# A change to a kernel

A Trainium2 kernel in raw Bass. Each change is traced through the code before it is run; then its result is given, and at the end why.

## The inputs

From the reference program:

~~~python
D_MODEL = 1024
BATCH = 1
SEQ = 1024
DEPTH = 1
DEC_BATCH = 1
DEC_SEQ = 32
PAST_LEN = 256
CHUNK = 64
N_META = 16
HEAD_DIM = 64
A_HEADS = 8
A_KV_HEADS = 2
A_GROUP = A_HEADS // A_KV_HEADS
A_WINDOW = 128
A_WIN_CHUNKS = A_WINDOW // CHUNK
B_HEADS = 8
SB_BLOCK = 128
ROPE_THETA = 10000.0
N_GROUPS = 4
EXPERTS_PER_GROUP = 8
N_EXPERTS = N_GROUPS * EXPERTS_PER_GROUP
TOP_K = 2
D_EXPERT = 512
MOE_BLOCK = 128
LN_EPS = 1e-5
NEG_INF = -1e30
ALPHA = (2 * DEPTH) ** 0.25
BETA_INIT = (8 * DEPTH) ** -0.25
A_Q = A_HEADS * HEAD_DIM
A_KV = A_KV_HEADS * HEAD_DIM
B_W = B_HEADS * HEAD_DIM
OFF_QA = 0
OFF_KA = OFF_QA + A_Q
OFF_VA = OFF_KA + A_KV
OFF_QB = OFF_VA + A_KV
OFF_KB = OFF_QB + B_W
OFF_VB = OFF_KB + B_W
OFF_GA = OFF_VB + B_W
OFF_GB = OFF_GA + D_MODEL
IN_W = OFF_GB + D_MODEL
kernel_name = 'hybrid_swa_sink_stickbreak_hmoe_stream'
~~~

The reference program's inputs, by name, type and shape:

~~~text
x_prompt: float32 [1, 1024, 1024]
x_sample: float32 [1, 32, 1024]
cache_a_k: float32 [1, 1, 128, 2, 64]
cache_a_v: float32 [1, 1, 128, 2, 64]
cache_b_k: float32 [1, 1, 256, 8, 64]
cache_b_v: float32 [1, 1, 256, 8, 64]
meta_tokens: float32 [16, 1024]
w_in: float32 [1, 1024, 4352]
attn_sinks: float32 [1, 8]
w_oa: float32 [1, 512, 1024]
w_ob: float32 [1, 512, 1024]
w_out: float32 [1, 1024, 1024]
ln1_g: float32 [1, 1024]
ln1_b: float32 [1, 1024]
w_router_group: float32 [1, 1024, 4]
b_router_group: float32 [1, 4]
w_router_expert: float32 [1, 1024, 32]
b_router_expert: float32 [1, 32]
w_gate: float32 [1, 32, 1024, 512]
w_up: float32 [1, 32, 1024, 512]
w_down: float32 [1, 32, 512, 1024]
ln2_g: float32 [1, 1024]
ln2_b: float32 [1, 1024]
~~~

## The kernel

This version passes the check below. Parts that the changes do not touch are left out, as marked.

~~~python
from contextlib import ExitStack
import concourse.bass as bass
from concourse import mybir
ALU = mybir.AluOpType
ACT = mybir.ActivationFunctionType
AX = mybir.AxisListType
F32 = mybir.dt.float32
F32R = mybir.dt.float32r
I32 = mybir.dt.int32
U32 = mybir.dt.uint32
P = 128
D = 1024
SEQ, DEC, META, PAST = 1024, 32, 16, 256
TOK = SEQ + DEC + META
LIVE = SEQ + DEC
SAM, MET = SEQ, SEQ + DEC
KD = D // P
HD = 64
NH = 8
PAIRS = NH // 2
NT = SEQ // P
AWIN = 128
NE, NG, EPG = 32, 4, 8
DE = 512
MAXBLK = NE + 2 * LIVE // P
# ... lines 26 to 28 left out
SCALE = HD ** -0.5
ZCAP = 40.0
C_QA, C_KA, C_VA, C_QB, C_KB, C_VB = 0, 4, 5, 6, 10, 14
NCH = 18
NROPE = C_VA
TCUT = (0, 358, 716, 1072)
TW = LIVE // 3
BAND = META + 2 * P
AKEYS = DEC + AWIN + META
# ... lines 38 to 45 stand in the diff
NUNIT = len(UNITS)
UPP = NUNIT // PAIRS
BW = META + 3 * P
SKEYS = META + PAST + DEC
def width(n):
    return SKEYS if n == NUNIT else P * (UNITS[n][3] - UNITS[n][2]) + (META if UNITS[n][2] == 0 else 0)
# ... lines 52 to 73 left out
K_BAND = 7 * P
# ... lines 75 to 81 left out
def build(nc, io):
    with ExitStack() as ctx:
# ... lines 84 to 89 left out
        class Region:
            def __init__(self, base):
                self.at = base
            def take(self, name, shape, dt=F32):
                n = 4
                for k in shape[1:]:
                    n *= k
                t = nc.alloc_sbuf_tensor_at(name, shape, dt, offset=self.at)
                self.at += (n + 31) // 32 * 32
                assert self.at <= limit, (name, self.at, limit)
                return t
            def split(self, name, shape):
                hi = self.take(name + "_hi", shape, F32R)
                raw = nc.alloc_sbuf_tensor_at(name + "_raw", shape, F32, offset=self.at)
                return raw, hi, self.take(name + "_lo", shape, F32R)
        ps = ctx.enter_context(nc.psum_tensor("ps", [P, 8, 512], F32))
        keep = Region((nc.sbuf_base + 31) // 32 * 32)
        const = keep.take("const", [P, K_N])
        ident, ntri, nones, sup, ones, blkmask, rot = (const[:, k:k + P] for k in range(0, 7 * P, P))
        amask = const[:, K_BAND:K_BAND + BAND]
        zero = const[:, K_BAND:K_BAND + 1]
        smask = const[0:DEC, K_SMASK:K_SMASK + NH * DEC]
        iota = const[:, K_IOTA:K_IOTA + MAXBLK + 1]
        sinks = keep.take("sinks", [P, NH])
        sinks_s = keep.take("sinks_s", [P, 2])
        base = keep.at
        r = Region(base)
        xraw, xh, xl = r.split("xT", [P, KD, TOK])
        U = r.take("U", [P, NCH, TOK])
# ... lines 119 to 144 stand in the diff
        assert a_keys.at <= work - (NCH - C_QB) * TOK * 4
        r = Region(work)
        qh = r.take("qh", [P, SEQ], F32R)
        ql = r.take("ql", [P, SEQ], F32R)
        vn = [r.take(f"vn{n}", [P, NT, P]) for n in range(2)]
        vall_m = r.take("vall_m", [META, PAIRS, P])
        vall_s = r.take("vall_s", [DEC, PAIRS, P])
# ... lines 152 to 250 left out
        def s(name):
            if name not in sems:
                sems[name] = sem(name)
            return sems[name]
# ... lines 255 to 259 left out
        def halves(t):
            return t.rearrange("p (a c) -> p a c", a=2)
        def as_f32(t):
            return t.bitcast(F32)
        @block.sync
        def _(sp):
# ... lines 266 to 272 stand in the diff
            sp.dma_start(sinks[:], io["sinks"].partition_broadcast(P)).then_inc(s("const_in"), 16)
            for g in range(2):
                for h in range(4):
# ... lines 276 to 295 stand in the diff
            sp.dma_start(cv_b[:], io["cv_b"]).then_inc(s("cache_in"), 16)
            sp.wait_ge(s("b_turn"), TURN_OF_V[0] + 1)
            sp.dma_start(ck_b[:], io["ck_b"]).then_inc(s("cache_in"), 16)
            sp.wait_ge(s("s_out"), 2)
            for n in range(3):
                sp.dma_start(graw[n][:], io["w_mix"][0, n]).then_inc(s(f"g_in{n}"), 16)
            with sp.Fori(1, KD) as i:
# ... lines 303 to 308 left out
            sp.wait_ge(s("m_out"), 3 * KD + 1)
            for k in range(KD):
                sp.dma_start(oraw[:, k, :], io["w_out"][k]).then_inc(s(f"k_in{k}"), 16)
                if k == 0:
                    for n in range(2):
                        sp.dma_start(xn[n][:], io["x_nat"][P * n:P * n + P, :]).then_inc(s(f"xn_in{n}"), 16)
                    for dst, src in ((g1, "ln1_g"), (b1, "ln1_b"), (g2, "ln2_g"), (b2, "ln2_b"), (rbias, "b_r")):
                        sp.dma_start(dst[:], io[src].partition_broadcast(P)).then_inc(s("ln_in"), 16)
                    sp.dma_start(wr[:], io["w_r"]).then_inc(s("ln_in"), 16)
            sp.wait_ge(s("zeros"), 1)
            sp.dma_start(tok_table.rearrange("(p c) o -> p (c o)", p=P), zeros_i[:]).then_inc(s("stored"), 16)
# ... lines 320 to 346 left out
            for t in range(NTL):
                M = rows_of(t)
                sp.wait_ge(s("out_done"), t + 1)
                sp.dma_start(io["y"][P * t:P * t + M, :], on[t % 2][0:M, :]).then_inc(s(f"y_out{t % 2}"), 16)
            sp.wait_ge(s("stored"), 16 * 5)
            sp.wait_ge(s("y_out0"), 16 * ((NTL + 1) // 2))
# ... lines 353 to 442 stand in the diff
                for g in range(2):
                    last = pe.transpose(a_block(2 * nb + g)[0:META, :], e[:, g, 0:META], ident)
# ... lines 445 to 451 stand in the diff
                    pe.transpose(a_block(g), e[:, g, DEC:DEC + AWIN], ident)
                    pe.transpose(a_block(2 + g)[0:META, :], e[:, g, DEC + AWIN:AKEYS], ident)
                    last = pe.transpose(a_block(4 + g)[0:DEC, :], e[:, g, 0:DEC], ident)
                last.then_inc(s("a_turn"), 1)
# ... lines 456 to 498 stand in the diff
                last = pe.transpose(ps[0:DEC, 7, P * p:P * p + P], U[:, C_VB + p, SAM:MET], ident)
            last.then_inc(s("b_vsmall"), 1)
            def b_block(k):
                return ps[:, 4 + k // 4, P * (k % 4):P * (k % 4) + P]
            def b_scores(n):
                p, i, lo, hi = UNITS[n]
                W, k0 = width(n), META + P * lo if lo else 0
# ... lines 506 to 511 left out
                for q, k in ((qh, kh), (ql, kh), (qh, kl)):
                    for a in range(2):
                        rows = slice(HD * a, HD * a + HD)
                        last = pe.matmul(ps[:, 2 * (n % 2) + a, 0:W], q[rows, P * i:P * i + P], k[rows, k0:k0 + W],
                                         start=q is qh and k is kh, stop=k is kl and not opens(n),
                                         skip_group_check=True)
                if opens(n):
                    for a in range(2):
                        last = pe.matmul(ps[:, 2 * (n % 2) + a, W - P:W], mask_r[:], ident_r[:], start=False, stop=True,
                                         skip_group_check=True)
# ... lines 522 to 539 left out
            def b_values(n):
# ... lines 541 to 549 left out
                for t in range(hi - lo + (lo == 0)):
                    for a in range(2):
                        rows = slice(HD * a, HD * a + HD)
                        x = wt[n % 2][:, P * (2 * t + a):P * (2 * t + a) + P]
                        meta = t == hi - lo
                        last = pe.matmul(ps[rows, 6 + tile % 2, 0:P],
                                         vall_m[:, p, rows] if meta else vn[p % 2][:, lo + t, rows],
                                         x[0:META, :] if meta else x, start=opens(n) and t == 0, stop=meta,
                                         skip_group_check=True)
                last.then_inc(s("b_pv"), 1)
            def s_scores():
# ... lines 561 to 564 left out
                for a in range(2):
                    rows = slice(HD * a, HD * a + HD)
# ... lines 567 to 589 left out
            def s_values():
# ... lines 591 to 593 left out
                for a in range(2):
                    rows = slice(HD * a, HD * a + HD)
                    for m in range(PAIRS):
                        h = 2 * m + a
                        o = ps[rows, 6 + a, DEC * m:DEC * m + DEC]
                        for k, v in enumerate((cv_b[:, 0, HD * h:HD * h + HD], cv_b[:, 1, HD * h:HD * h + HD],
                                               vall_m[:, m, rows], vall_s[:, m, rows])):
                            at = P * (4 * a + k) + DEC * m
# ... lines 602 to 622 left out
            def mix_thirds(i, odd):
                for j in range(3):
                    bank = 4 * ((odd + j) % 2)
                    cols = slice(TW * j, TW * j + TW)
                    for n in range(3):
# ... lines 628 to 633 left out
                        for k in range(KD):
# ... lines 635 to 637 left out
                            else:
# ... lines 639 to 641 left out
                                first, end = k % 4 == 0, k % 4 == 3
# ... lines 643 to 762 left out
            nb = pe.value_load(last_blk[0:1, NE - 1:NE], min_val=NE - 1, max_val=MAXBLK - 1) + 1
            with pe.Fori(1, nb) as b:
                e = pe.value_load(blk_i[0:1, 0, bass.ds(b, 1)], min_val=0, max_val=NE - 1)
                block_mm(b, e, False)
        @block.scalar
        def _(act):
            act.preload_act_table_set("natural_log_exp_and_others")
            for k in range(KD):
                act.wait_ge(s(f"k_in{k}"), 16)
                act.activation(xh[:, k, :], xraw[:, k, :], ACT.Copy).then_inc(s("x_hi"), 1)
# ... lines 773 to 828 stand in the diff
            def stage_kq(p):
                act.activation(kh[:, 0:META], U[:, C_KB + p, MET:TOK], ACT.Copy).then_inc(s("b_hikq"), 1)
                act.activation(kh[:, META:META + SEQ], U[:, C_KB + p, 0:SEQ], ACT.Copy).then_inc(s("b_hikq"), 1)
                act.activation(qh[:], U[:, C_QB + p, 0:SEQ], ACT.Copy, scale=SCALE).then_inc(s("b_hikq"), 1)
            def weigh(n):
                W, z = width(n), ps[:, 2 * (n % 2):2 * (n % 2) + 2, 0:width(n)]
# ... lines 835 to 837 left out
                act.activation(keep_b[n % 2][:, :, 0:W], z, ACT.Sigmoid, scale=-1.0).then_inc(s("b_keep"), 1)
                if n >= 3:
                    act.wait_ge(s("b_turn"), TURN_OF_W[n - 3] + 1)
                act.activation(wgt[n % 3][:, :, 0:W], z, ACT.Sigmoid).then_inc(s("b_sig"), 1)
            def turned(k):
                return ps[:, 4:6, :].rearrange("p b c -> p (b c)")[:, 0:P * k]
            def drain_turn(n):
# ... lines 845 to 849 left out
                act.activation(wt[n % 2][:, 0:P * k], turned(k), ACT.Copy).then_inc(s("b_turned"), 1)
# ... lines 851 to 876 left out
            for a in range(2):
                rows = slice(HD * a, HD * a + HD)
# ... lines 879 to 930 left out
            def route_exp(t):
                M = rows_of(t)
                act.wait_ge(s("r_nmax"), t + 1)
                act.activation(col(M, 4, 0, 4), col(M, 0, 0, 4), ACT.Exp, bias=col(M, 3, 0, 1),
                               accum_out=col(M, 5, 0, 1)).then_inc(s("r_exp"), 1)
# ... lines 936 to 1015 left out
            nb = act.value_load(last_blk[0:1, NE - 1:NE], min_val=NE - 1, max_val=MAXBLK - 1) + 1
            drain_y(nb)
# ... lines 1018 to 1028 left out
        def _(dve):
            steps = [0]
            def link(ins):
                steps[0] += 1
                ins.then_inc(s("dve_step"), 1)
                dve.wait_ge(s("dve_step"), steps[0])
            dve.memset(ropet[0][:, 0:1], 0.0).then_inc(s("rope_sin"), 1)
            for k in range(KD):
                dve.wait_ge(s("x_hi"), k + 1)
                dve.tensor_tensor(xl[:, k, :], xraw[:, k, :], as_f32(xh[:, k, :]), ALU.subtract
                                  ).then_inc(s("x_split"), 1)
                if k < 2:
# ... lines 1041 to 1118 stand in the diff
                dve.wait_ge(s("b_hikq"), 3 * p + 1)
                dve.tensor_tensor(kl[:, 0:META], U[:, C_KB + p, MET:TOK], as_f32(kh[:, 0:META]), ALU.subtract
                                  ).then_inc(s("b_lokq"), 1)
                dve.wait_ge(s("b_hikq"), 3 * p + 2)
                dve.tensor_tensor(kl[:, META:META + SEQ], U[:, C_KB + p, 0:SEQ], as_f32(kh[:, META:META + SEQ]),
                                  ALU.subtract).then_inc(s("b_lokq"), 1)
                dve.wait_ge(s("b_hikq"), 3 * p + 3)
                dve.scalar_tensor_tensor(out=ql[:], in0=U[:, C_QB + p, 0:SEQ], scalar=SCALE,
                                         in1=as_f32(qh[:]), op0=ALU.mult, op1=ALU.subtract
                                         ).then_inc(s("b_lokq"), 1)
            def sticks(n):
                W, x = width(n), left[n % 2]
# ... lines 1131 to 1133 left out
                if not opens(n):
                    dve.wait_ge(s("b_scan"), 2 * n)
                    first = BW - width(n - 1)
# ... lines 1137 to 1147 left out
                dve.tensor_tensor(w, w, x[:, :, BW + 1 - W:BW + 1], ALU.mult).then_inc(s("b_w"), 1)
            def drain_of(n):
# ... lines 1150 to 1152 left out
                dve.tensor_copy(U[:, C_QB + p, P * i:P * i + P], ps[:, 6 + tile % 2, 0:P]).then_inc(s("b_out"), 1)
# ... lines 1154 to 1168 left out
            def mix_of(i, odd, last):
                for j in range(3):
                    bank = (odd + j) % 2
# ... lines 1172 to 1391 left out
            def shift2(t):
# ... lines 1393 to 1396 left out
                dve.tensor_tensor(on[n][0:M, :], yg[t % YB][0][0:M, :], b2[0:M, :], ALU.add).then_inc(s("out_done"), 1)
            for t in range(NTL):
# ... lines 1399 to 1401 left out
                link(dve.scalar_tensor_tensor(out=f, in0=yg[n][1][0:M, :], scalar=prow[0:M, t, 1:2], in1=f,
                                              op0=ALU.mult, op1=ALU.add))
                link(dve.scalar_tensor_tensor(out=f, in0=hkeep[0:M, t, :], scalar=ALPHA, in1=f, op0=ALU.mult,
                                              op1=ALU.add))
                stats(NTL + t, M, f)
                if t:
                    shift2(t - 1)
            shift2(NTL - 1)
# ... lines 1410 to 1417 stand in the diff
                pool.tensor_tensor(qal[i % 2][:], U[:, C_QA:C_QA + 4, P * i:P * i + P], as_f32(qah[i % 2][:]),
                                   ALU.subtract).then_inc(s("a_qlo"), 1)
            pool.wait_ge(s("a_out"), NUA + 1)
            for dst, src in ((ident_r, ident), (mask_r, blkmask)):
                last = pool.tensor_copy(dst[:], src)
# ... lines 1423 to 1427 left out
            pool.wait_ge(s("stored"), 16 * 5)
            def rstd(n, M):
# ... lines 1430 to 1434 left out
                pool.tensor_tensor(v[:, 5:6], v[:, 3:4], v[:, 4:5], ALU.mult).then_inc(s("rstd"), 1)
            def gain(n, x, g):
                pool.wait_ge(s("normed"), n + 1)
                pool.tensor_tensor(x, x, g, ALU.mult).then_inc(s("gained"), 1)
# ... lines 1439 to 1445 left out
            for t in range(NTL):
# ... lines 1447 to 1451 left out
                pool.tensor_tensor(h, h, b1[0:M, :], ALU.add).then_inc(s("h_done"), 1)
# ... lines 1453 to 1499 left out
            nb = pool.value_load(last_blk[0:1, NE - 1:NE], min_val=NE - 1, max_val=MAXBLK - 1) + 1
# ... lines 1501 to 1520 left out
def constants(np):
    i = np.arange(P)
    rot = np.zeros((P, P), np.float32)
# ... lines 1524 to 1542 left out
def lay_out(np, x):
    a = {k: np.asarray(v) for k, v in x.items()}
    const, cos, sin = constants(np)
# ... lines 1546 to 1583 left out
    io = {k: nc.dram_tensor(k, v.shape, mybir.dt.from_np(v.dtype), kind="ExternalInput").ap()
          for k, v in arrays.items()}
    for k, shape in _OUTS.items():
        io[k] = nc.dram_tensor(k, shape, F32, kind="ExternalOutput").ap()
# ... lines 1588 to 1596 left out
~~~

## The check

Each version is built for the chip and then run in the instruction-level simulator with its race detector on. The run must end, and the outputs must be finite and agree with the reference within bounds. A version can fail by a data race, a semaphore race, a deadlock, NaN or inf, wrong values, a read of memory that it has not written, or a refusal by the build. The simulator fills memory that was never written with NaN and refuses most reads of bytes that still belong to an earlier tile.

## Change 1, to the kernel above

~~~diff
--- before.py
+++ after.py
@@ -38,8 +38,16 @@
 NUA = NT * PAIRS
 def a_width(n):
     return AKEYS if n == NUA else BAND - (P if n < PAIRS else 0)
-def a_slot(n):
-    return slice(2 * (n % 2), 2 * (n % 2) + 2)
+CHUNKS = [C_VA, C_KA, *range(C_QA, C_KA), *range(C_QB, NCH)]
+FIRST = 6
+ROPED = CHUNKS[1:FIRST]
+AHEAD = 3
+assert 3 * (NCH - FIRST) == NUA + 1 + AHEAD
+Z_A, TURN_A, OUT_A, FILL = 3, 1, 0, 5
+def rope_bank(r, j):
+    return (6 if r < NROPE - 1 else Z_A) + j % 2
+def fill_bank(k, j):
+    return FILL + j if k >= FIRST else 3 * (k % 2) + j
 PIECES = [[(0, 1)], [(0, 2)], [(0, 3)], [(2, 4), (0, 2)], [(2, 5), (0, 2)], [(3, 6), (0, 3)],
           [(4, 7), (2, 4), (0, 2)], [(5, 8), (2, 5), (0, 2)]]
 UNITS = [(p, i, lo, hi) for p in range(PAIRS) for i in range(NT) for lo, hi in PIECES[i]]
@@ -119,26 +127,26 @@
         work = r.at
         r = Region(work)
         wraw, whi, wlo = zip(*[r.split(f"win{n}", [P, KD, P]) for n in range(2)])
+        kah = r.take("kah", [P, NT - 1, BAND], F32R)
+        kal = r.take("kal", [P, NT - 1, BAND], F32R)
+        van = r.take("van", [P, NT, P])
+        van_m = r.take("van_m", [META, P])
+        van_s = r.take("van_s", [DEC, P])
+        ck_a = r.take("ck_a", [P, AWIN])
+        cv_a = r.take("cv_a", [P, P])
+        rope_at = r.at
         cos = r.take("cos", [P, TOK])
         sin = r.take("sin", [P, TOK])
         ropet = [r.take(f"ropet{n}", [P, 360]) for n in range(3)]
-        r = Region(work)
-        van = r.take("van", [P, NT, P])
-        van_m = r.take("van_m", [META, P])
-        van_s = r.take("van_s", [DEC, P])
-        kah = r.take("kah", [P, NT - 1, BAND], F32R)
-        kal = r.take("kal", [P, NT - 1, BAND], F32R)
+        r = Region(rope_at)
         qah = [r.take(f"qah{n}", [P, 4, P], F32R) for n in range(2)]
         qal = [r.take(f"qal{n}", [P, 4, P], F32R) for n in range(2)]
         qas_s = r.take("qas_s", [P, 4, DEC])
-        ident_a = r.take("ident_a", [P, P], F32R)
-        mask_a = r.take("mask_a", [P, 2 * P], F32R)
-        sink8 = r.take("sink8", [P, NH + 2])
-        prob = [r.take(f"prob{n}", [P, 2, BAND + 1]) for n in range(3)]
-        pts = [r.take(f"pts{n}", [P, 6 * P]) for n in range(2)]
-        stat = [r.take(f"stat{n}", [P, 4, 2]) for n in range(3)]
-        ck_a = r.take("ck_a", [P, AWIN])
-        cv_a = r.take("cv_a", [P, P])
+        prob = [r.take(f"prob{n}", [P, 2, BAND]) for n in range(2)]
+        pts = r.take("pts", [P, 6 * P])
+        stat = [r.take(f"stat{n}", [P, 5, 2]) for n in range(2)]
+        rden = r.take("rden", [P, 2])
+        nsink = r.take("nsink", [P, NH + 2])
         a_keys = Region(work - (NCH - C_KA) * TOK * 4)
         kh = a_keys.take("kh", [P, META + SEQ], F32R)
         kl = a_keys.take("kl", [P, META + SEQ], F32R)
@@ -266,7 +274,7 @@
             for k in range(KD):
                 sp.dma_start(xraw[:, k, :], io["xT"][:, k, :]).then_inc(s(f"k_in{k}"), 16)
                 if k < 2:
-                    sp.dma_start(wraw[k][:], io["w_u"][k]).then_inc(s(f"w_in{k}"), 16)
+                    sp.dma_start(wraw[k][:], io["w_u"][CHUNKS[k]]).then_inc(s(f"w_in{k}"), 16)
             sp.dma_start(const[:], io["const"]).then_inc(s("const_in"), 16)
             sp.dma_start(cos[:], io["cos"]).then_inc(s("const_in"), 16)
             sp.dma_start(sin[:], io["sin"]).then_inc(s("const_in"), 16)
@@ -276,20 +284,20 @@
                     sp.dma_start(sinks_s[DEC * h:DEC * h + DEC, g:g + 1],
                                  io["sinks"][4 * g + h:4 * g + h + 1].partition_broadcast(DEC)
                                  ).then_inc(s("const_in"), 16)
-            with sp.Fori(1, NCH // 2) as i:
-                for n in range(2):
-                    sp.wait_ge(s("u_mm"), 2 * (i - 1) + (n + 1))
-                    sp.dma_start(wraw[n][:], io["w_u"][bass.ds(2 * i + n, 1)].rearrange("a p k c -> (a p) k c")
-                                 ).then_inc(s(f"w_in{n}"), 16)
-            sp.wait_ge(s("u_out"), NCH)
-            sp.dma_start(io["vat"], U[:, C_VA, SEQ - AWIN:MET]).then_inc(s("stored"), 16)
+            for k in range(2, NCH):
+                sp.wait_ge(s("u_mm"), 3 * (k - 1))
+                sp.dma_start(wraw[k % 2][:], io["w_u"][CHUNKS[k]]).then_inc(s(f"w_in{k % 2}"), 16)
+                if k == FIRST + 1:
+                    sp.wait_ge(s("u_out"), 3)
+                    sp.dma_start(io["vat"], U[:, C_VA, SEQ - AWIN:MET]).then_inc(s("stored"), 16)
+                    sp.wait_ge(s("rope_done"), 3)
+                    sp.dma_start(io["kat"], U[:, C_KA, SEQ - AWIN:MET]).then_inc(s("stored"), 16)
+                    sp.dma_start(ck_a[:], io["ck_a"]).then_inc(s("cache_in"), 16)
+                    sp.dma_start(cv_a[:], io["cv_a"]).then_inc(s("cache_in"), 16)
+            sp.wait_ge(s("u_out"), 3 * NCH)
             sp.dma_start(io["kvb"], U[:, C_KB:NCH, 0:MET]).then_inc(s("stored"), 16)
-            sp.wait_ge(s("rope_done"), 3 * NROPE)
-            sp.dma_start(io["kat"], U[:, C_KA, SEQ - AWIN:MET]).then_inc(s("stored"), 16)
             sp.dma_start(y_rows[NE * P:MAXBLK * P, :].rearrange("(b p) d -> p b d", p=P),
                          U[:, C_KB:C_KB + 1, 0:D].to_broadcast([P, MAXBLK - NE, D])).then_inc(s("stored"), 16)
-            sp.dma_start(ck_a[:], io["ck_a"]).then_inc(s("cache_in"), 16)
-            sp.dma_start(cv_a[:], io["cv_a"]).then_inc(s("cache_in"), 16)
             sp.wait_ge(s("stored"), 16 * 4)
             sp.wait_ge(s("cache_in"), 16 * 2)
             sp.wait_ge(s("b_lokq"), 3)
@@ -353,90 +361,91 @@
             sp.wait_ge(s("y_out1"), 16 * (NTL // 2))
         @block.tensor
         def _(pe):
-            def project(i, first, rope=None):
-                for n in range(2):
-                    pe.wait_ge(s("w_split"), 2 * i + (n + 1))
-                    if not first:
-                        pe.wait_ge(s("u_out"), 2 * (i - 1) + (n + 1))
-                    for k in range(KD):
-                        if first and n == 0:
-                            pe.wait_ge(s("x_split"), k + 1)
-                        for c in range(3):
-                            a, b = TCUT[c], TCUT[c + 1]
-                            o = ps[:, 3 * n + c, 0:b - a]
-                            pe.matmul(o, whi[n][:, k, :], xh[:, k, a:b], start=k == 0, stop=False)
-                            pe.matmul(o, whi[n][:, k, :], xl[:, k, a:b], start=False, stop=False)
-                            last = pe.matmul(o, wlo[n][:, k, :], xh[:, k, a:b], start=False, stop=k == KD - 1)
-                    last.then_inc(s("u_mm"), 1)
-                    if n == 0 and rope is not None:
-                        for j in range(3):
-                            a, b = TCUT[j], TCUT[j + 1]
-                            if j != 1:
-                                pe.wait_ge(s("rope_sin"), 3 * rope + (j + 1 if j == 0 else 2))
-                            pe.matmul(ps[:, 6 + j % 2, 0:b - a], rot, U[:, bass.ds(rope, 1), a:b].rearrange(
-                                "p o c -> p (o c)"), start=True, stop=True).then_inc(s("rope_swap"), 1)
-            project(0, True)
-            with pe.Fori(1, NCH // 2 - NROPE) as i:
-                project(i, False)
-            pe.wait_ge(s("const_in"), 16 * 12)
-            with pe.Fori(0, NROPE) as c:
-                project(c + (NCH // 2 - NROPE), False, c)
-            pe.wait_ge(s("u_out"), NCH)
+            def multiply(k, j, kk):
+                a, b = TCUT[j], TCUT[j + 1]
+                n, o = k % 2, ps[:, fill_bank(k, j), 0:b - a]
+                pe.matmul(o, whi[n][:, kk, :], xh[:, kk, a:b], start=kk == 0, stop=False)
+                pe.matmul(o, whi[n][:, kk, :], xl[:, kk, a:b], start=False, stop=False)
+                return pe.matmul(o, wlo[n][:, kk, :], xh[:, kk, a:b], start=False, stop=kk == KD - 1)
+            def project(k):
+                pe.wait_ge(s("w_split"), k + 1)
+                if k >= 2:
+                    pe.wait_ge(s("u_out"), 3 * (k - 1))
+                for kk in range(KD):
+                    if k == 0:
+                        pe.wait_ge(s("x_split"), kk + 1)
+                    for j in range(3):
+                        last = multiply(k, j, kk)
+                        if kk == KD - 1:
+                            last.then_inc(s("u_mm"), 1)
+            def project_third(f):
+                k, j = FIRST + f // 3, f % 3
+                if j == 0:
+                    pe.wait_ge(s("w_split"), k + 1)
+                pe.wait_ge(s("u_out"), 3 * (k - 1) + j + (1 if k > FIRST else 0))
+                for kk in range(KD):
+                    last = multiply(k, j, kk)
+                last.then_inc(s("u_mm"), 1)
+            def swap(r):
+                pe.wait_ge(s("u_out"), 3 * (r + 2))
+                for j in range(3):
+                    a, b = TCUT[j], TCUT[j + 1]
+                    if j != 1:
+                        pe.wait_ge(s("rope_sin"), 3 * r + (j + 1 if j == 0 else 2))
+                    pe.matmul(ps[:, rope_bank(r, j), 0:b - a], rot, U[:, ROPED[r], a:b], start=True, stop=True
+                              ).then_inc(s("rope_swap"), 1)
+            for k in range(FIRST):
+                project(k)
+                if k == 1:
+                    pe.wait_ge(s("const_in"), 16 * 12)
+                if k >= 2:
+                    swap(k - 2)
             for t in range(NT):
-                pe.transpose(ps[:, 4 + t // 4, P * (t % 4):P * (t % 4) + P], U[:, C_VA, P * t:P * t + P], ident)
-            pe.transpose(ps[0:DEC, 2, 0:P], U[:, C_VA, SAM:MET], ident)
-            pe.transpose(ps[0:META, 3, 0:P], U[:, C_VA, MET:TOK], ident).then_inc(s("va_tr"), 1)
+                pe.transpose(ps[:, TURN_A + t // 4, P * (t % 4):P * (t % 4) + P], U[:, C_VA, P * t:P * t + P], ident)
+            pe.transpose(ps[0:DEC, OUT_A, 0:P], U[:, C_VA, SAM:MET], ident)
+            pe.transpose(ps[0:META, OUT_A, P:2 * P], U[:, C_VA, MET:TOK], ident).then_inc(s("va_tr"), 1)
+            project_third(0)
+            swap(NROPE - 1)
+            pe.wait_ge(s("rope_done"), 3 * (NROPE - 1))
+            project_third(1)
             def a_block(k):
-                return ps[:, 4 + k // 4, P * (k % 4):P * (k % 4) + P]
-            def a_sink(n, g):
-                bank, W = ps[:, 2 * (n % 2) + g, :], a_width(n)
-                if n == NUA:
-                    return pe.matmul(bank[:, W:W + 1], ident, sink8[:, NH + g:NH + g + 1], start=False, stop=True,
-                                     skip_group_check=True)
-                h = 4 * g + n % PAIRS
-                return pe.matmul(bank[:, W:W + 1], ones[0:1, :], sink8[0:1, h:h + 1], start=False, stop=True,
-                                 skip_group_check=True)
+                return ps[:, TURN_A + k // 4, P * (k % 4):P * (k % 4) + P]
             def a_scores(n):
                 i, m = divmod(n, PAIRS)
                 W, w = a_width(n), max(i - 1, 0)
-                if n >= 2:
-                    pe.wait_ge(s("a_exp"), 2 * n - 2)
-                if n == 0:
+                if n:
+                    pe.wait_ge(s("a_mask"), n)
+                else:
                     pe.wait_ge(s("a_klo"), 3)
-                    pe.wait_ge(s("a_const"), 4)
                 if m == 0:
                     pe.wait_ge(s("a_qlo"), i + 1)
                 for q, k in ((qah, kah), (qal, kah), (qah, kal)):
                     for g in range(2):
                         rows = slice(HD * g, HD * g + HD)
-                        pe.matmul(ps[:, 2 * (n % 2) + g, 0:W], q[i % 2][rows, m, :], k[rows, w, 0:W],
-                                  start=q is qah and k is kah, stop=False, skip_group_check=True)
-                for g in range(2):
-                    pe.matmul(ps[:, 2 * (n % 2) + g, META:W], ident_a[:], mask_a[:, 2 * P - (W - META):2 * P],
-                              start=False, stop=False, skip_group_check=True)
-                for g in range(2):
-                    last = a_sink(n, g)
+                        last = pe.matmul(ps[:, Z_A + g, 0:W], q[i % 2][rows, m, :], k[rows, w, 0:W], start=q is qah and
+                                         k is kah, stop=k is kal)
                 last.then_inc(s("a_z"), 1)
             def as_scores():
                 n = NUA
-                pe.wait_ge(s("a_exp"), 2 * n - 2)
+                pe.wait_ge(s("a_mask"), n)
                 pe.wait_ge(s("cache_in"), 16 * 2)
                 pe.wait_ge(s("as_staged"), 1)
                 for g in range(2):
                     rows = slice(HD * g, HD * g + HD)
                     q = qas_s[rows].rearrange("p h q -> p (h q)")
-                    o = ps[:, 2 * (n % 2) + g, :]
-                    pe.matmul(o[:, 0:DEC], q, U[rows, C_KA, SAM:MET], start=True, stop=False, skip_group_check=True)
-                    pe.matmul(o[:, DEC:DEC + AWIN], q, ck_a[rows, :], start=False, stop=False, skip_group_check=True)
-                    pe.matmul(o[:, DEC + AWIN:AKEYS], q, U[rows, C_KA, MET:TOK], start=False, stop=False,
-                              skip_group_check=True)
-                    last = a_sink(n, g)
+                    o = ps[:, Z_A + g, :]
+                    pe.matmul(o[:, 0:DEC], q, U[rows, C_KA, SAM:MET], start=True, stop=True)
+                    pe.matmul(o[:, DEC:DEC + AWIN], q, ck_a[rows, :], start=True, stop=True)
+                    last = pe.matmul(o[:, DEC + AWIN:AKEYS], q, U[rows, C_KA, MET:TOK], start=True, stop=True)
                 last.then_inc(s("a_z"), 1)
             def a_turn(n):
                 nb = 1 if n < PAIRS else 2
-                e = prob[n % 3]
+                e = prob[n % 2]
                 pe.wait_ge(s("a_prob"), 2 * n + 2)
-                pe.wait_ge(s("a_turned"), n)
+                if n:
+                    pe.wait_ge(s("a_turned"), n)
+                else:
+                    pe.wait_ge(s("va_out"), 4)
                 for t in range(nb):
                     for g in range(2):
                         pe.transpose(a_block(2 * t + g), e[:, g, META + P * t:META + P * t + P], ident)
@@ -445,7 +454,7 @@
                 last.then_inc(s("a_turn"), 1)
             def as_turn():
                 n = NUA
-                e = prob[n % 3]
+                e = prob[n % 2]
                 pe.wait_ge(s("a_prob"), 2 * n + 2)
                 pe.wait_ge(s("a_turned"), n)
                 for g in range(2):
@@ -456,43 +465,43 @@
             def a_values(n):
                 i, nb = n // PAIRS, 1 if n < PAIRS else 2
                 pe.wait_ge(s("a_turned"), n + 1)
-                if n >= 2:
-                    pe.wait_ge(s("a_out"), n - 1)
+                if n:
+                    pe.wait_ge(s("a_out"), n)
                 for t in range(nb + 1):
                     for g in range(2):
-                        rows, x = slice(HD * g, HD * g + HD), pts[n % 2][:, P * (2 * t + g):P * (2 * t + g) + P]
+                        rows, x = slice(HD * g, HD * g + HD), pts[:, P * (2 * t + g):P * (2 * t + g) + P]
                         if t < nb:
                             v = van[:, i - nb + 1 + t, rows]
                         else:
                             v, x = van_m[:, rows], x[0:META, :]
-                        last = pe.matmul(ps[rows, 6 + n % 2, 0:P], v, x, start=t == 0, stop=t == nb,
+                        last = pe.matmul(ps[rows, OUT_A, 0:P], v, x, start=t == 0, stop=t == nb,
                                          skip_group_check=True)
                 last.then_inc(s("a_pv"), 1)
             def as_values():
                 n = NUA
                 pe.wait_ge(s("a_turned"), n + 1)
-                pe.wait_ge(s("a_out"), n - 1)
+                pe.wait_ge(s("a_out"), n)
                 for k, v in enumerate((cv_a, van_m, van_s)):
                     for g in range(2):
                         rows = slice(HD * g, HD * g + HD)
-                        x = pts[n % 2][0:(P, META, DEC)[k], P * (2 * k + g):P * (2 * k + g) + P]
-                        last = pe.matmul(ps[rows, 6 + n % 2, 0:P], v[:, rows], x, start=k == 0, stop=k == 2,
+                        x = pts[0:(P, META, DEC)[k], P * (2 * k + g):P * (2 * k + g) + P]
+                        last = pe.matmul(ps[rows, OUT_A, 0:P], v[:, rows], x, start=k == 0, stop=k == 2,
                                          skip_group_check=True)
                 last.then_inc(s("a_pv"), 1)
-            pe.wait_ge(s("va_out"), 4)
             a_scores(0)
-            a_scores(1)
+            project_third(2)
             for n in range(NUA):
-                if n + 2 < NUA:
-                    a_scores(n + 2)
-                elif n + 2 == NUA:
+                if n + 1 < NUA:
+                    a_scores(n + 1)
+                else:
                     as_scores()
                 a_turn(n)
-                if n:
-                    a_values(n - 1)
+                project_third(n + AHEAD)
+                a_values(n)
             as_turn()
-            a_values(NUA - 1)
+            project_third(NUA + AHEAD)
             as_values()
+            pe.wait_ge(s("u_out"), 3 * NCH)
             pe.wait_ge(s("a_out"), NUA + 1)
             for p in range(PAIRS):
                 pe.transpose(ps[0:META, 6, P * p:P * p + P], U[:, C_VB + p, MET:TOK], ident)
@@ -773,56 +782,60 @@
                 if k < 2:
                     act.wait_ge(s(f"w_in{k}"), 16)
                     act.activation(whi[k][:], wraw[k][:], ACT.Copy).then_inc(s("w_hi"), 1)
-            with act.Fori(0, NCH // 2) as i:
-                for n in range(2):
-                    act.wait_ge(s("u_mm"), 2 * i + (n + 1))
-                    for c in range(3):
-                        a, b = TCUT[c], TCUT[c + 1]
-                        last = act.activation(U[:, bass.ds(2 * i + n, 1), a:b], ps[:, 3 * n + c, 0:b - a], ACT.Copy)
-                    last.then_inc(s("u_out"), 1)
+            def evacuate(k, j):
+                a, b = TCUT[j], TCUT[j + 1]
+                act.wait_ge(s("u_mm"), 3 * k + j + 1)
+                act.activation(U[:, CHUNKS[k], a:b], ps[:, fill_bank(k, j), 0:b - a], ACT.Copy).then_inc(s("u_out"), 1)
+            for k in range(FIRST):
+                for j in range(3):
+                    evacuate(k, j)
+                if k == FIRST - 2:
+                    act.wait_ge(s("rope_done"), 3)
+                    act.activation(kah[:, :, 0:META], U[:, C_KA:C_KA + 1, MET:TOK].to_broadcast([P, NT - 1, META]), ACT.Copy
+                                   ).then_inc(s("a_khi"), 1)
+                    for k in range(2):
+                        act.activation(kah[:, :, META + P * k:META + P * k + P],
+                                       U[:, C_KA, P * k:P * k + P * (NT - 1)].rearrange("p (t c) -> p t c", c=P), ACT.Copy
+                                       ).then_inc(s("a_khi"), 1)
             act.wait_ge(s("va_tr"), 1)
             for j in range(2):
-                act.activation(van[:, 4 * j:4 * j + 4, :], ps[:, 4 + j, :].rearrange("p (t c) -> p t c", t=4),
+                act.activation(van[:, 4 * j:4 * j + 4, :], ps[:, TURN_A + j, :].rearrange("p (t c) -> p t c", t=4),
                                ACT.Copy).then_inc(s("va_out"), 1)
-            act.activation(van_s[:], ps[0:DEC, 2, 0:P], ACT.Copy).then_inc(s("va_out"), 1)
-            act.activation(van_m[:], ps[0:META, 3, 0:P], ACT.Copy).then_inc(s("va_out"), 1)
-            act.wait_ge(s("rope_done"), 3 * NROPE)
+            act.activation(van_s[:], ps[0:DEC, OUT_A, 0:P], ACT.Copy).then_inc(s("va_out"), 1)
+            act.activation(van_m[:], ps[0:META, OUT_A, P:2 * P], ACT.Copy).then_inc(s("va_out"), 1)
             def a_stage_q(i):
                 if i >= 2:
                     act.wait_ge(s("a_z"), PAIRS * (i - 1))
                 act.activation(qah[i % 2][:], U[:, C_QA:C_QA + 4, P * i:P * i + P], ACT.Copy).then_inc(s("a_qhi"), 1)
             def a_exp(n):
-                W, st = a_width(n), stat[n % 3]
-                act.wait_ge(s("a_nmax"), n + 1)
-                if n >= 3:
-                    act.wait_ge(s("a_turn"), n - 2)
+                e, st = prob[n % 2], stat[n % 2]
+                act.wait_ge(s("a_nmax"), 2 * n + 1)
                 for g in range(2):
-                    act.activation(prob[n % 3][:, g, 0:W + 1], ps[:, 2 * (n % 2) + g, 0:W + 1], ACT.Exp,
-                                   bias=st[:, 1, g:g + 1], scale=SCALE, accum_out=st[:, 2, g:g + 1]
-                                   ).then_inc(s("a_exp"), 1)
+                    act.activation(e[:, g, 0:a_width(n)], e[:, g, 0:a_width(n)], ACT.Exp, bias=st[:, 1, g:g + 1],
+                                   scale=SCALE, accum_out=st[:, 3, g:g + 1]).then_inc(s("a_exp"), 1)
+                act.wait_ge(s("a_nmax"), 2 * n + 2)
+                act.activation(st[:, 4, :], st[:, 2, :], ACT.Exp).then_inc(s("a_exp"), 1)
             def a_drain(n):
                 k = 4 if n < PAIRS else 6
                 act.wait_ge(s("a_turn"), n + 1)
-                if n >= 2:
-                    act.wait_ge(s("a_pv"), n - 1)
-                act.activation(pts[n % 2][:, 0:P * k], ps[:, 4:6, :].rearrange("p b c -> p (b c)")[:, 0:P * k], ACT.Copy
-                               ).then_inc(s("a_turned"), 1)
-            act.activation(kah[:, :, 0:META], U[:, C_KA:C_KA + 1, MET:TOK].to_broadcast([P, NT - 1, META]), ACT.Copy
-                           ).then_inc(s("a_khi"), 1)
-            for k in range(2):
-                act.activation(kah[:, :, META + P * k:META + P * k + P],
-                               U[:, C_KA, P * k:P * k + P * (NT - 1)].rearrange("p (t c) -> p t c", c=P), ACT.Copy
-                               ).then_inc(s("a_khi"), 1)
-                if k == 0:
-                    a_stage_q(0)
+                if n:
+                    act.wait_ge(s("a_pv"), n)
+                act.activation(pts[:, 0:P * k], ps[:, TURN_A:TURN_A + 2, :].rearrange("p b c -> p (b c)")[:, 0:P * k],
+                               ACT.Copy).then_inc(s("a_turned"), 1)
+            evacuate(FIRST, 0)
+            act.wait_ge(s("rope_done"), 3 * NROPE)
+            a_stage_q(0)
+            evacuate(FIRST, 1)
             a_stage_q(1)
             a_exp(0)
-            for n in range(NUA):
-                a_exp(n + 1)
+            evacuate(FIRST, 2)
+            for n in range(NUA + 1):
+                a_drain(n)
+                if n < NUA:
+                    a_exp(n + 1)
                 if n % PAIRS == 0 and 0 < n // PAIRS < NT - 1:
                     a_stage_q(n // PAIRS + 1)
-                a_drain(n)
-            a_drain(NUA)
+                evacuate(FIRST + (n + AHEAD) // 3, (n + AHEAD) % 3)
             act.wait_ge(s("a_out"), NUA + 1)
             act.wait_ge(s("stored"), 16 * 4)
             act.preload_act_table_set("sigmoid_and_others")
@@ -1041,78 +1054,91 @@
                     dve.wait_ge(s("w_hi"), k + 1)
                     dve.tensor_tensor(wlo[k][:], wraw[k][:], as_f32(whi[k][:]), ALU.subtract
                                       ).then_inc(s("w_split"), 1)
-            def split_pair(i):
-                for n in range(2):
-                    dve.wait_ge(s(f"w_in{n}"), 16 * i + 16)
-                    dve.tensor_copy(whi[n][:], wraw[n][:]).then_inc(s("w_hi"), 1)
-                    dve.wait_ge(s("w_hi"), 2 * i + (n + 1))
-                    dve.tensor_tensor(wlo[n][:], wraw[n][:], as_f32(whi[n][:]), ALU.subtract
-                                      ).then_inc(s("w_split"), 1)
-            def rotate(c):
+            def split_weights(k):
+                n = k % 2
+                dve.wait_ge(s(f"w_in{n}"), 16 * (k // 2) + 16)
+                dve.tensor_copy(whi[n][:], wraw[n][:]).then_inc(s("w_hi"), 1)
+                dve.wait_ge(s("w_hi"), k + 1)
+                dve.tensor_tensor(wlo[n][:], wraw[n][:], as_f32(whi[n][:]), ALU.subtract).then_inc(s("w_split"), 1)
+            def rotate(r):
                 for j in range(3):
                     a, b = TCUT[j], TCUT[j + 1]
-                    t, u = ropet[j][:, 0:b - a], U[:, bass.ds(c, 1), a:b].rearrange("p o c -> p (o c)")
-                    dve.wait_ge(s("rope_swap"), 3 * c + (j + 1))
-                    dve.tensor_tensor(t, ps[:, 6 + j % 2, 0:b - a], sin[:, a:b], ALU.mult).then_inc(s("rope_sin"), 1)
+                    t, u = ropet[j][:, 0:b - a], U[:, ROPED[r], a:b]
+                    dve.wait_ge(s("rope_swap"), 3 * r + (j + 1))
+                    dve.tensor_tensor(t, ps[:, rope_bank(r, j), 0:b - a], sin[:, a:b], ALU.mult
+                                      ).then_inc(s("rope_sin"), 1)
                     dve.tensor_tensor(u, u, cos[:, a:b], ALU.mult).then_inc(s("rope_cos"), 1)
-                    dve.wait_ge(s("rope_sin"), 3 * c + (j + 2))
-                    dve.wait_ge(s("rope_cos"), 3 * c + (j + 1))
+                    dve.wait_ge(s("rope_sin"), 3 * r + (j + 2))
+                    dve.wait_ge(s("rope_cos"), 3 * r + (j + 1))
                     dve.tensor_tensor(u, u, t, ALU.add).then_inc(s("rope_done"), 1)
-            with dve.Fori(1, NCH // 2 - NROPE) as i:
-                split_pair(i)
+            split_weights(2)
+            split_weights(3)
             dve.wait_ge(s("const_in"), 16 * 12)
-            with dve.Fori(0, NROPE) as c:
-                split_pair(c + (NCH // 2 - NROPE))
-                rotate(c)
-            dve.wait_ge(s("u_mm"), NCH)
+            for r in range(NROPE):
+                rotate(r)
+                if r < NROPE - 1:
+                    split_weights(r + 4)
+                if r == NROPE - 2:
+                    dve.wait_ge(s("a_khi"), 1)
+                    dve.tensor_tensor(kal[:, :, 0:META], U[:, C_KA:C_KA + 1, MET:TOK].to_broadcast([P, NT - 1, META]),
+                                      as_f32(kah[:, :, 0:META]), ALU.subtract).then_inc(s("a_klo"), 1)
+                    for k in range(2):
+                        dve.wait_ge(s("a_khi"), k + 2)
+                        dve.tensor_tensor(kal[:, :, META + P * k:META + P * k + P],
+                                          U[:, C_KA, P * k:P * k + P * (NT - 1)].rearrange("p (t c) -> p t c", c=P),
+                                          as_f32(kah[:, :, META + P * k:META + P * k + P]), ALU.subtract
+                                          ).then_inc(s("a_klo"), 1)
             dve.wait_ge(s("rope_done"), 3 * NROPE)
             for n in range(3):
-                dve.memset(stat[n][:], 0.0).then_inc(s("m_out" if n == 2 else "m_read"), 1)
-            dve.tensor_scalar(sink8[:, 0:NH], sinks[:], 1.0 / SCALE, None, ALU.mult).then_inc(s("a_const"), 1)
-            dve.tensor_scalar(sink8[:, NH:NH + 2], sinks_s[:], 1.0 / SCALE, None, ALU.mult).then_inc(s("a_const"), 1)
-            dve.wait_ge(s("a_khi"), 1)
-            dve.tensor_tensor(kal[:, :, 0:META], U[:, C_KA:C_KA + 1, MET:TOK].to_broadcast([P, NT - 1, META]),
-                              as_f32(kah[:, :, 0:META]), ALU.subtract).then_inc(s("a_klo"), 1)
-            for k in range(2):
-                dve.wait_ge(s("a_khi"), k + 2)
-                dve.tensor_tensor(kal[:, :, META + P * k:META + P * k + P],
-                                  U[:, C_KA, P * k:P * k + P * (NT - 1)].rearrange("p (t c) -> p t c", c=P),
-                                  as_f32(kah[:, :, META + P * k:META + P * k + P]), ALU.subtract
-                                  ).then_inc(s("a_klo"), 1)
-            def a_max(n):
-                st = stat[n % 3]
+                dve.memset(rden[:], 0.0).then_inc(s("m_out" if n == 2 else "m_read"), 1)
+            link(dve.tensor_scalar(nsink[:, 0:NH], sinks[:], -1.0, None, ALU.mult))
+            link(dve.tensor_scalar(nsink[:, NH:NH + 2], sinks_s[:], -1.0, None, ALU.mult))
+            def a_soft(n):
+                W, st, e, z = a_width(n), stat[n % 2], prob[n % 2], ps[:, Z_A:Z_A + 2, 0:a_width(n)]
+                sink, less = (x[:, NH * k:NH * k + 2] if n == NUA else x[:, n % PAIRS:n % PAIRS + 5:4]
+                              for k, x in enumerate((sinks_s if n == NUA else sinks, nsink)))
                 dve.wait_ge(s("a_z"), n + 1)
-                dve.tensor_reduce(st[:, 0, :], ps[:, a_slot(n), 0:a_width(n) + 1], AX.X, ALU.max
-                                  ).then_inc(s("a_max"), 1)
+                if n >= 2:
+                    dve.wait_ge(s("a_turn"), n - 1)
+                if n == NUA:
+                    dve.tensor_copy(e[:, :, 0:W], z).then_inc(s("a_mask"), 1)
+                else:
+                    dve.tensor_tensor(e[:, :, 0:W], z, amask[:, BAND - W:BAND].rearrange("p (o k) -> p o k", o=1
+                                      ).to_broadcast([P, 2, W]), ALU.add).then_inc(s("a_mask"), 1)
+                dve.wait_ge(s("a_mask"), n + 1)
+                dve.tensor_reduce(st[:, 0, :], e[:, :, 0:W], AX.X, ALU.max).then_inc(s("a_max"), 1)
                 dve.wait_ge(s("a_max"), n + 1)
-                dve.tensor_scalar(st[:, 1, :], st[:, 0, :], -SCALE, None, ALU.mult).then_inc(s("a_nmax"), 1)
+                dve.scalar_tensor_tensor(out=st[:, 1, :], in0=st[:, 0, :], scalar=-SCALE, in1=less, op0=ALU.mult,
+                                         op1=ALU.min).then_inc(s("a_nmax"), 1)
+                dve.wait_ge(s("a_nmax"), 2 * n + 1)
+                dve.tensor_tensor(st[:, 2, :], sink, st[:, 1, :], ALU.add).then_inc(s("a_nmax"), 1)
             def a_norm(n):
-                st, W = stat[n % 3], a_width(n)
-                dve.wait_ge(s("a_exp"), 2 * n + 2)
-                dve.reciprocal(st[:, 3, :], st[:, 2, :]).then_inc(s("a_rden"), 1)
+                st, W = stat[n % 2], a_width(n)
+                dve.wait_ge(s("a_exp"), 3 * n + 3)
+                dve.tensor_tensor(st[:, 0, :], st[:, 3, :], st[:, 4, :], ALU.add).then_inc(s("a_den"), 1)
+                dve.wait_ge(s("a_den"), n + 1)
+                dve.reciprocal(rden[:], st[:, 0, :]).then_inc(s("a_rden"), 1)
                 dve.wait_ge(s("a_rden"), n + 1)
                 for g in range(2):
-                    e = prob[n % 3][:, g, 0:W]
-                    dve.tensor_scalar(e, e, st[:, 3, g:g + 1], None, ALU.mult).then_inc(s("a_prob"), 1)
+                    e = prob[n % 2][:, g, 0:W]
+                    dve.tensor_scalar(e, e, rden[:, g:g + 1], None, ALU.mult).then_inc(s("a_prob"), 1)
             def a_take(n):
                 dve.wait_ge(s("a_pv"), n + 1)
                 if n == NUA:
                     dve.tensor_copy(U[:, C_QA:C_QA + 4, SAM:MET],
-                                    ps[:, 6 + n % 2, 0:P].rearrange("p (h q) -> p h q", h=4)).then_inc(s("a_out"), 1)
+                                    ps[:, OUT_A, 0:P].rearrange("p (h q) -> p h q", h=4)).then_inc(s("a_out"), 1)
                 else:
                     i, m = divmod(n, PAIRS)
-                    dve.tensor_copy(U[:, C_QA + m, P * i:P * i + P], ps[:, 6 + n % 2, 0:P]).then_inc(s("a_out"), 1)
-            a_max(0)
-            a_max(1)
+                    dve.tensor_copy(U[:, C_QA + m, P * i:P * i + P], ps[:, OUT_A, 0:P]).then_inc(s("a_out"), 1)
+            a_soft(0)
+            a_norm(0)
             for n in range(NUA):
-                a_norm(n)
-                if n >= 2:
-                    a_take(n - 2)
-                if n + 2 <= NUA:
-                    a_max(n + 2)
-            a_norm(NUA)
-            for n in range(NUA - 2, NUA + 1):
+                a_soft(n + 1)
+                a_norm(n + 1)
+                if n % 3 == 1 and n < 3 * (NCH - FIRST - 2):
+                    split_weights(FIRST + 2 + n // 3)
                 a_take(n)
+            a_take(NUA)
             dve.wait_ge(s("a_out"), NUA + 1)
             dve.wait_ge(s("stored"), 16 * 4)
             def stage_rest(p):
@@ -1410,8 +1436,6 @@
         @block.gpsimd
         def _(pool):
             pool.wait_ge(s("rope_done"), 3 * NROPE)
-            pool.tensor_copy(ident_a[:], ident).then_inc(s("a_const"), 1)
-            pool.tensor_copy(mask_a[:], amask[:, META:BAND]).then_inc(s("a_const"), 1)
             pool.tensor_copy(qas_s[:], U[:, C_QA:C_QA + 4, SAM:MET]).then_inc(s("as_staged"), 1)
             for i in range(NT):
                 pool.wait_ge(s("a_qhi"), i + 1)
~~~

### Trace

1. The hunks in order.
 - Header: `a_slot` goes; `CHUNKS`, `FIRST`=6, `ROPED`, `AHEAD`=3, `rope_bank` and `fill_bank` arrive. Banks: Z_A 3-4, TURN_A 1-2, OUT_A 0, fill 5-7.
 - Layout: `kah`, `kal`, `van`, `van_m`, `van_s`, `ck_a`, `cv_a` move beyond the weight buffers. `prob` and `stat` drop to two, `pts` to one; `rden` and `nsink` are new.
 - sync: weights load by `CHUNKS[k]`; the vat, kat and cache DMAs move up.
 - tensor: projection is unrolled and, from chunk position 6, split into thirds placed between attention steps. The sink and mask matmuls go.
 - scalar: `evacuate(k, j)` per third, with kah staging after position 4; `a_exp` works in place in `prob`.
 - vector: `split_weights`, `rotate`, `a_soft`, `a_norm`, `a_take`.
 - gpsimd: the two `a_const` copies go.

2. Do the chunk lists add up? `CHUNKS` = [5, 4, 0, 1, 2, 3, 6..17], 18 entries. `ROPED` = [4, 0, 1, 2, 3], which is NROPE = 5. The assert gives 3*12 = 36 = 32+1+3. Thirds f = 0..35 are issued as 0, 1, 2, then n+3 for n = 0..31, then 35. `evacuate` runs f = 0, 1, 2 and then 3..35. The counts match.

3. Space from `work`: each `split` takes two buffers, since raw shares lo's bytes, so the weights take 16384. The kept block takes 7616*2+4096+4*512 = 21376. The later overlay takes 4096*2+512+4352+3072+128+32+64 = 16352, against 12896 for cos, sin and ropet. The sum is 54112 per partition. Below it lie x at 68608, U at 77184 and roughly 6000 of constants, so about 205900 in all plus `nc.sbuf_base`. That is about 7000 below 208 KiB; the line that defines `limit` is left out.

4. Weight reload: `sp.wait_ge(s("u_mm"), 3 * (k - 1))`. At k = 2 the value is 3, chunk 0 done. At k = 8 it is 21, f = 2 done. At k = 17 it is 48, position 15 done. `split_weights(8)` runs at n = 1, and tensor needs it at f = 6, in trip n = 3. At n = 4 position 9 needs u_mm 24, which is f = 5, issued at n = 2. The last split, at n = 28, is position 17. No cycle appears.

5. Attention pipeline, could it lock? `a_soft(1)` needs a_z 2, and `a_scores(1)` needs a_mask 1 from `a_soft(0)`. `a_exp(1)` follows `a_drain(0)`, which needs a_turn 1, and that needs a_prob 2 from `a_norm(0)`. In a middle trip n, `a_values(n)` needs a_out n, from `a_take(n-1)`, placed after `a_norm(n)`; that needs `a_drain(n-1)` and `a_exp(n)`. `a_drain(n)` needs a_pv n, already issued. At the end `as_turn` waits for a_prob 66, which `a_norm(32)` gives. The chain advances.

6. Reuse inside it: `a_soft(n)` rewrites `prob[n % 2]` after a_turn n-1, so the transposes of n-2 are finished. Single `pts` is protected by a_pv n before `a_drain(n)`. Bank 0 is protected by a_out n, banks 1-2 by a_turned n, banks 3-4 by a_mask n. The first uses of banks 0-2 in attention wait for va_out 4. `nsink` writes pass through `link`. Every one of these has its wait.

7. First chunks, positions 0..5, use banks `3 * (k % 2) + j`: even positions 0-2, odd positions 3-5. `project(k)` waits for u_out 3*(k-1), so position k-2, in the same banks, is drained. `swap(r)` for r = 0..3 uses banks 6-7 and waits for u_out 3*(r+2), up to 15 at r = 3, which covers the roped chunk. The va transposes after `swap(3)` write banks 0-2, last filled by position 4, drained at u_out 15. Those are ordered.

8. Next is `project_third(0)`: k = 6, j = 0, bank 5. Which data was in bank 5? Position 5 with j = 2: `fill_bank(5, 2)` = 3+2 = 5. Its evacuation is the eighteenth u_out increment. The wait is `3 * (k - 1) + j + (1 if k > FIRST else 0)` = 15+0+0 = 15, meaning only positions 0..4 are drained. The first matmul then has start=True and overwrites bank 5.

9. Does another wait supply 18? Tensor's earlier ones are u_out 12 in `project(5)`, u_out 15 in `swap(3)`, rope_sin 10 and 11, and w_split 7. `split_weights(6)` follows `rotate(2)` and waits for w_in0, whose DMA waits for u_mm 15; none of these involves the scalar engine's drain of position 5. rope_sin 11 comes from `rotate(3)` j = 1, which waits for rope_swap 11 only. The vector engine's a_khi waits come later, and those kah copies precede position 5's evacuation anyway. `swap(NROPE - 1)`, which waits for u_out 18, is issued after `project_third(0)`. Nothing closes it.

10. On the scalar side, `evacuate(5, 2)` waits for u_mm 18, posted at the end of `project(5)`, and reads `ps[:, 5, 0:356]`. That wait orders the read after its producer, but leaves it free to run beside u_mm 19's matmuls. The scalar engine may also be late here: before position 5 it waits for rope_done 3 and makes three kah copies. The Trainium skill's PSUM page says a TensorE write and a ScalarE read on one bank and quadrant at once is a collision, and that the chip does not arbitrate. Even without simultaneity, the old values may be lost.

11. Remaining thirds: f = 1 and f = 2 use banks 6 and 7, last read by `rotate(3)`, and rope_done 12 precedes them. Later thirds wait for 3*(k-1)+j+1, the same bank one chunk back: at k = 7, j = 0 it is 19, correct. `swap(4)` writes banks 3-4 after u_out 18. `a_scores(0)` writes banks 3-4 after a_qlo 1, behind rope_done 15. Only bank 5's handover is open.

12. Early stores: vat waits for u_out 3 and kat for rope_done 3, with "stored" reaching 64 over four DMAs before the U area is reused. `ck_a` and `cv_a` have bytes of their own now. The cos overlay is written only behind rope_done 15.

13. Weighing: one fault is left, the unordered scalar read and tensor write of bank 5 between position 5, third 2, and position 6, third 0. A favourable schedule could keep the values right, but no semaphore path orders the pair, so the race detector should report it first. The forecast is a data race.

Verdict before the run: it fails with a data race (chance of passing: 6 in 100).

### Result

The version failed with a data race.

~~~text
PsumBankConflict: PSUM bank conflict (core 0): PE WRITE(ps) and the earlier Activation READ(ps) both use PSUM bank 5, partitions 0-31, and nothing orders them: the earlier instruction is Activation instruction #31 and engine PE is only synchronized with Activation instructions through #25.
Prior Instruction I-5646 : ACT Activation wait:S[u_mm]>=18 out=[dt.float32@U_55_set+3932:[[19296, 128], [1, 356]]] in=[dt.float32@ps_set+2560:[[4096, 128], [1, 356]], 0, 1, 0] func=ActivationFunctionType.Copy  update:S[u_out]++1
Current Instruction I-943 :  PE Matmult wait:S[u_out]>=15 out=[dt.float32@ps_set+2560:[[4096, 128], [1, 358]]] in=[dt.float32r@xT_hi_52_set:[[8576, 128], [1, 358]], dt.float32r@win0_hi_56_set:[[1024, 128], [1, 128]]] start_tensor_calc=True stop_tensor_calc=False tile_size=(128, 128) tile_position=(0, 0) 
~~~

## Trying a fix

Steps 8 to 10 found this. The Activation READ, I-5646 with u_mm>=18, is `evacuate(5, 2)`; the PE WRITE into bank 5, I-943, is the first matmul of `project_third(0)`, whose u_out>=15 must become 18. Synchronization through #25 leaves #31 uncovered.

~~~diff
--- before.py
+++ after.py
@@ -383,5 +383,5 @@
                 if j == 0:
                     pe.wait_ge(s("w_split"), k + 1)
-                pe.wait_ge(s("u_out"), 3 * (k - 1) + j + (1 if k > FIRST else 0))
+                pe.wait_ge(s("u_out"), max(3 * FIRST, 3 * (k - 1) + j + 1))
                 for kk in range(KD):
                     last = multiply(k, j, kk)
~~~

For k = 6 all three thirds now wait for u_out 18, the drain of position 5; from k = 7 the counts stay 19 and up. The scalar engine reaches 18 needing only u_mm 18 and rope_done 3, both independent of `project_third(0)`, so no deadlock follows. Space is unchanged. The remaining risk is a fault hidden behind this early stop, for instance the three unlinked memsets of `rden` or a left-out line. Chance of passing: 84 in 100.

The patched version failed with a data race.

~~~text
RaceCondition: Single-core race (core 0)
WRITE(rden_84) without proper synchronization with prior op WRITE(rden_84) which is DVE instruction #72, but this WRITE is only synchronized with DVE instructions through #71.
Prior Instruction I-7233 : DVE Memset wait:S[rope_done]>=15 out=[dt.float32@rden_84_set:[[2, 128], [1, 2]]] mode=Const constant=0  update:S[m_read]++1
Current Instruction I-7234 : DVE Memset out=[dt.float32@rden_84_set:[[2, 128], [1, 2]]] mode=Const constant=0  update:S[m_read]++1
~~~

### A second try, on top of the first

The first fault is gone: the bank 5 conflict no longer shows, and a second fault that it hid now does. Prior I-7233 is the first `dve.memset(rden[:], 0.0)`, DVE #72, after the wait rope_done>=15. Current I-7234 is the second trip's memset of the same [2, 128], [1, 2] bytes. It carries no wait, so the engine is synchronized only through #71. The change replaced `stat[n][:]` with `rden[:]`, because only two `stat` tiles remain, so three writes fall on one tile; the third would race too. A repair can separate them or supply waits or explicit drains, and must keep two m_read increments and one m_out. Clearing `rden` and both `stat` tiles gives three disjoint targets. The linked `nsink` writes order all three before the tiles' next writers.

~~~diff
--- before.py
+++ after.py
@@ -1090,6 +1090,6 @@
                                           ).then_inc(s("a_klo"), 1)
             dve.wait_ge(s("rope_done"), 3 * NROPE)
-            for n in range(3):
-                dve.memset(rden[:], 0.0).then_inc(s("m_out" if n == 2 else "m_read"), 1)
+            for n, t in enumerate((rden, *stat)):
+                dve.memset(t[:], 0.0).then_inc(s("m_out" if n == 2 else "m_read"), 1)
             link(dve.tensor_scalar(nsink[:, 0:NH], sinks[:], -1.0, None, ALU.mult))
             link(dve.tensor_scalar(nsink[:, NH:NH + 2], sinks_s[:], -1.0, None, ALU.mult))
~~~

The three memsets now touch separate bytes, all behind rope_done 15, and both semaphore counts stay as they were. `dve_step` waits follow before `a_soft(0)` and the first `reciprocal`, while the scalar engine reaches `stat` through a_nmax. No space is added. Later reuse of `rden` is ordered through a_prob, a_turn and a_exp. A third hidden fault, deeper in attention or at the handover to the next phase, remains possible. Chance of passing: 83 in 100.

The patched version passed the check.

The pass confirms both hunks together; the second was never run alone. It was not run on a chip. Bank 5 is now ordered, and thirds 1 and 2 gain no order, since `swap(4)` already waits for 18. "must become 18" is too strong: moving that swap first would also do. "needing only" omits the opening k_in and w_in waits. The memset hunk separates writes of identical zeros and restores `stat` clearing. That the counts of `m_read` must be kept rests on waits in lines left out.

## Why change 1 failed

A PSUM bank may be refilled only after its real last reader is done. The old loop kept fixed banks `3 * n + c` and waited for u_out of the chunk that last used them, so one formula held throughout. At position 6 the layout switches from `3 * (k % 2) + j` to `FILL + j`, and the formula for one position back no longer names that reader.

The Trainium skill's PSUM page says that a TensorE write beside a ScalarE read on one bank and quadrant raises a collision and spoils the read. On a chip the drain could therefore read wrong values if the two overlap; that was not run.

The second fault has its own rule: between two vector-engine writes to the same bytes the race detector wants a wait that covers the first write's completion, or an explicit drain between them, although both run on one engine. Before the change the three memsets went to three different `stat` tiles, so none was needed. Here all the writes store zeros, so their order alone cannot change the value left in `rden`.

The trace in hindsight. The forecast was right about the first stop. Step 8 decided it, with bank 5 on both sides and a wait of 15 against the eighteenth increment; step 9 searched for another path.

Step 13's count, "one fault is left", is false. The change also aimed three unordered memsets at `rden`, which step 1 lists only as a new buffer, and the second run reported them. The patched version needed both repairs.

One detail in step 9 is false: "rope_sin 11 comes from `rotate(3)` j = 1, which waits for rope_swap 11 only". The opening memset already gives rope_sin 1 and three rotations bring it to 10, so 11 comes from `rotate(3)` j = 0, behind rope_swap 10. Neither involves the drain of position 5, so the finding stands.

Step 3 rested on left-out lines for the constants and `limit`. The result shows that the build completed.

To carry over. When a change switches a PSUM bank formula partway through a sequence, find the real last reader of each bank at the first trip after the switch and compare its semaphore count with the wait; the steady-state formula may hold everywhere else. When a loop over several tiles is pointed at one tile, check its repeated writes against each other as well.
